# A change to a kernel

A Trainium2 kernel in Tile. Each change is traced through the code before it is run; then its result is given, and at the end why.

## The inputs

From the reference program:

~~~python
D_MODEL = 1024
BATCH = 1
SEQ = 256
DEPTH = 2
GRID_W = 64
EPS = 1e-6
NA_HEADS = 8
NA_HEAD_DIM = 64
NA_WIN_R = 8
NA_WIN_C = 16
NA_QCOLS = 16
NA_KCOLS = 2 * NA_WIN_C
GLA_HEADS = 4
GLA_DK = 64
GLA_DV = 128
GLA_GATE_RANK = 16
GLA_GATE_TAU = 16.0
GLA_CHUNK = 64
MLA_HEADS = 4
MLA_Q_RANK = 256
MLA_KV_RANK = 256
MLA_NOPE = 128
MLA_ROPE = 64
MLA_V = 128
MLA_QBLOCK = 128
ROPE_THETA = 10000.0
D_FF = 2816
N_BRANCH = 3
NA_W = NA_HEADS * NA_HEAD_DIM
GLA_QK_W = GLA_HEADS * GLA_DK
GLA_V_W = GLA_HEADS * GLA_DV
MLA_QK_HEAD = MLA_NOPE + MLA_ROPE
MLA_V_W = MLA_HEADS * MLA_V
IN_SPLITS = (NA_W, NA_W, NA_W,
             GLA_QK_W, GLA_QK_W, GLA_V_W, GLA_V_W, GLA_GATE_RANK, GLA_GATE_RANK,
             MLA_Q_RANK, MLA_KV_RANK, MLA_ROPE,
             N_BRANCH * D_MODEL)
D_IN = 6752
kernel_name = "hybrid_na_gla_mla_macaron_encoder"
~~~

The reference program's inputs, by name, type and shape:

~~~text
x: float32 [1, 256, 1024]
ffn1_norm: float32 [2, 1024]
ffn1_w1: float32 [2, 1024, 2816]
ffn1_w3: float32 [2, 1024, 2816]
ffn1_w2: float32 [2, 2816, 1024]
mix_norm: float32 [2, 1024]
w_in: float32 [2, 1024, 6752]
na_q_norm: float32 [2, 64]
na_k_norm: float32 [2, 64]
na_rpb: float32 [2, 8, 15, 31]
gla_gf_up: float32 [2, 16, 256]
gla_gf_bias: float32 [2, 256]
gla_gb_up: float32 [2, 16, 256]
gla_gb_bias: float32 [2, 256]
gla_out_norm: float32 [2, 128]
mla_cq_norm: float32 [2, 256]
mla_ckv_norm: float32 [2, 256]
mla_w_uq: float32 [2, 256, 768]
mla_w_ukv: float32 [2, 256, 1024]
mla_q_norm: float32 [2, 192]
mla_k_norm: float32 [2, 192]
w_br_na: float32 [2, 512, 1024]
w_br_gla: float32 [2, 512, 1024]
w_br_mla: float32 [2, 512, 1024]
w_out: float32 [2, 1024, 1024]
ffn2_norm: float32 [2, 1024]
ffn2_w1: float32 [2, 1024, 2816]
ffn2_w3: float32 [2, 1024, 2816]
ffn2_w2: float32 [2, 2816, 1024]
~~~

## The kernel

This version passes the check below. Parts that the changes do not touch are left out, as marked.

~~~python
import numpy as np
import concourse.bass as bass
import concourse.tile as tile
from concourse import mybir
F32 = mybir.dt.float32
F32R = mybir.dt.float32r
BF = mybir.dt.bfloat16
I32 = mybir.dt.int32
AF = mybir.ActivationFunctionType
ALU = mybir.AluOpType
AX = mybir.AxisListType
DEPTH = 2
D = 1024
SEQ = 256
DFF = 2816
NCH = DFF // 256
NB = DFF // 128
EPS = 1e-6
GATE0 = 416
GATEN = 408
SPLIT_AHEAD = 2
RAW_BUFS = 3
HL_BUFS = 4
S2_BUFS = 31
FIRST_R = 2
ROW = {}
_o = 0
for _n, _w in (("gn", 128), ("qn", 192), ("kn", 192), ("cq", 256), ("ckv", 256)):
    ROW[_n] = (_o, _o + _w)
    _o += _w
ROWN = _o
COL = {"naq": 0, "nak": 1, "gf": 2, "gb": 4}
COLN = 6
class Task:
    def __init__(self, gen, wait):
        self.gen, self.wait, self.done = gen, wait, False
def body(tc, T):
    nc = tc.nc
    from contextlib import ExitStack
    ctx = ExitStack()
    with ctx:
        ctx.enter_context(tc.manual_schedule())
        cst = ctx.enter_context(tc.tile_pool(name="cst", bufs=1))
        wp = ctx.enter_context(tc.tile_pool(name="wp", bufs=1))
        sp = ctx.enter_context(tc.tile_pool(name="sp", bufs=1))
        sm = ctx.enter_context(tc.tile_pool(name="sm", bufs=1))
        pp = ctx.enter_context(tc.tile_pool(name="pp", bufs=1, space=bass.MemoryType.PSUM))
        PE, ACT, DVE, POOL = nc.tensor, nc.scalar, nc.vector, nc.gpsimd
        def s2(shape=(128, 512), dt=F32):
            return sp.tile(list(shape), dt, name="s2", tag="s2", bufs=S2_BUFS)
        def small(n, dt=F32, tag="sm", bufs=24):
            return sm.tile([128, n], dt, name=tag, tag=tag, bufs=bufs)
        def bank(tag, bufs):
            return pp.tile([128, 512], F32, name=tag, tag=tag, bufs=bufs)
        acc_t = lambda: bank("acc", 4)
        tr_t = lambda: bank("ta", 4)
        at_t = lambda: bank("ta", 4)
        units = []
        for l in range(DEPTH):
            W = T["layers"][l]
            for c in range(NB):
                units.append((W["f1_w13"][c], 2048))
            for u in range(NCH):
                units.append((W["f1_w2"][u], 2048))
            def add(nm):
                for kh in range(2):
                    units.append((W["in_" + nm][kh], 2048))
            add("m")
            add("gr")
            add("r")
            units.append((W["uq"], 1536))
            add("nv")
            add("nq")
            units.append((W["ukv"], 2048))
            add("gv")
            add("nk")
            for j in range(2):
                units.append((W["in_qk"][j], 2048))
            for g in range(4):
                for kh in range(2):
                    units.append((W["in_g"][g, kh], 4 * GATEN))
            for h in range(2):
                for kh in range(2):
                    units.append((W["in_late"][h, kh], 2048))
            for b in ("na", "mla", "gla"):
                for h in range(2):
                    units.append((W["br_" + b][h], 2048))
            for u in range(4):
                units.append((W["out"][u], 2048))
            for c in range(NB):
                units.append((W["f2_w13"][c], 2048))
            for u in range(NCH):
                units.append((W["f2_w2"][u], 2048))
        NU = len(units)
        raws, hls = {}, {}
        st = {"dma": 0, "hi": 0, "lo": 0, "next": 0}
        def dma_to(i):
            while st["dma"] <= min(i, NU - 1):
                j = st["dma"]
                ap, F = units[j]
                r = wp.tile([128, 2048], F32, name="raw", tag="raw", bufs=RAW_BUFS)
                if j == 0:
                    for q in range(4):
                        nc.sync.dma_start(out=r[:, q * 512:q * 512 + 512], in_=ap[:, q * 512:q * 512 + 512])
                else:
                    nc.sync.dma_start(out=r[:, :F], in_=ap)
                raws[j] = r
                st["dma"] += 1
        def half(p):
            j, h = divmod(p, 2)
            F = units[j][1]
            return j, h, slice(h * F // 2, (h + 1) * F // 2)
        def emit_hi():
            j, h, sl = half(st["hi"])
            dma_to(j)
            if h == 0:
                hls[j] = wp.tile([128, 2, 2048], F32R, name="hl", tag="hl", bufs=HL_BUFS)
            ACT.activation(out=hls[j][:, 0, sl], in_=raws[j][:, sl], func=AF.Copy)
            st["hi"] += 1
        def emit_lo():
            j, h, sl = half(st["lo"])
            hl, r = hls[j], raws[j]
            DVE.tensor_tensor(out=hl[:, 1, sl], in0=r[:, sl], in1=hl[:, 0, sl].bitcast(F32), op=ALU.subtract)
            st["lo"] += 1
            if h == 1:
                del raws[j]
                dma_to(j + RAW_BUFS)
        def split_to(n):
            n = min(n, 2 * NU)
            while st["lo"] < n:
                if st["hi"] == st["lo"]:
                    emit_hi()
                emit_lo()
        def unit():
            i = st["next"]
            st["next"] += 1
            split_to(2 * i + 3)
            return hls[i]
        def fill():
            lim = 2 * min(st["next"] + SPLIT_AHEAD, NU)
            while st["lo"] < st["hi"]:
                emit_lo()
            for _ in range(2 if st["hi"] < lim - 1 else 1):
                if st["hi"] < lim:
                    emit_hi()
        tasks = []
        def step(tk):
            try:
                tk.wait = next(tk.gen) or 1
            except StopIteration:
                tk.done = True
                tasks.remove(tk)
        def tick(fill_last=False):
            if not fill_last:
                fill()
            for tk in list(tasks):
                if tk.done:
                    continue
                tk.wait -= 1
                if tk.wait <= 0:
                    step(tk)
            if fill_last:
                fill()
        def spawn(gen, wait=1):
            tk = Task(gen, wait)
            tasks.append(tk)
            return tk
        def finish(tk):
            while not tk.done:
                step(tk)
        x = cst.tile([128, 2, D], F32, name="x")
        idt = cst.tile([128, 128], F32, name="idt")
        xT = cst.tile([128, 2, 2, 8, 128], F32R, name="xT")
        gates = cst.tile([128, 2, 2048], F32, name="gates")
        rope = cst.tile([128, 2, 2, 64], F32, name="rope")
        am = cst.tile([128, 64], I32, name="am")
        aT = [cst.tile([128, 2, 2, 128], F32, name=f"aT{t}") for t in range(2)]
        gcol = cst.tile([128, 8], F32, name="gcol")
        mhalf = cst.tile([128, 16], F32, name="mhalf")
        ones = cst.tile([128, 1], F32, name="ones")
        zT = cst.tile([32, 2, 256], F32R, name="zT")
        def load_consts():
            nc.sync.dma_start(out=rope, in_=T["rope"])
            nc.sync.dma_start(out=am, in_=T["am"])
            for t in range(2):
                POOL.memset(aT[t], 0.0)
        def load_gain(ap):
            g = small(8, tag="gain", bufs=2)
            nc.sync.dma_start(out=g, in_=ap)
            return g
        params = {}
        def load_params(l):
            W = T["layers"][l]
            row = sp.tile([128, ROWN], F32, name="row", tag="row", bufs=1)
            nc.sync.dma_start(out=row, in_=W["row"].partition_broadcast(128))
            col = sp.tile([128, COLN], F32, name="col", tag="col", bufs=2)
            nc.sync.dma_start(out=col, in_=W["col"])
            gup = sp.tile([32, 512], F32, name="gup", tag="gup", bufs=1)
            nc.sync.dma_start(out=gup, in_=W["gup"])
            params[l] = (row, col, gup)
        def junk(n):
            return sp.tile([128, 512], BF, name="junk", tag="junk", bufs=1)[:, :n]
        def split_bank(ps, hi, lo, n=512):
            ACT.activation(out=hi, in_=ps, func=AF.Copy)
            DVE.tensor_tensor(out=lo, in0=ps, in1=hi.bitcast(F32), op=ALU.subtract)
        rs_x = {}
        rs_sq, rs_b, ss_x = {}, {}, {}
        def xdst(t, h):
            return [xT[:, t, w, 4 * h:4 * h + 4, :].rearrange("p k n -> p (k n)") for w in range(2)]
        def norm_task(t, h, G):
            sl = slice(h * 512, h * 512 + 512)
            if h == 0:
                ss_x[t] = small(2)
            yield 1
            ps = tr_t()
            for k in range(4):
                PE.transpose(ps[:, k * 128:(k + 1) * 128], x[:, t, h * 512 + k * 128:h * 512 + k * 128 + 128], idt)
            for k in range(4):
                kk = 4 * h + k
                ACT.activation(out=xT[:, t, 0, kk, :], in_=ps[:, k * 128:(k + 1) * 128], func=AF.Copy,
                               scale=G[:, kk:kk + 1])
            for k in range(4):
                kk = 4 * h + k
                DVE.scalar_tensor_tensor(out=xT[:, t, 1, kk, :], in0=ps[:, k * 128:(k + 1) * 128],
                                         scalar=G[:, kk:kk + 1], in1=xT[:, t, 0, kk, :].bitcast(F32),
                                         op0=ALU.mult, op1=ALU.subtract)
            ACT.activation(out=junk(512), in_=x[:, t, sl], func=AF.Square, accum_out=ss_x[t][:, h:h + 1])
            if h == 1:
                rs_tk[t] = spawn(rs_task(t))
        rs_tk = {}
        def rs_task(t):
            ss = ss_x[t]
            DVE.tensor_tensor(out=ss[:, 0:1], in0=ss[:, 0:1], in1=ss[:, 1:2], op=ALU.add)
            r = rs_x[t] = small(1)
            DVE.tensor_scalar(ss[:, 1:2], ss[:, 0:1], 1.0 / D, EPS, op0=ALU.mult, op1=ALU.add)
            POOL.tensor_tensor(out=r, in0=ss[:, 1:2], in1=mhalf[:, 0:1], op=ALU.pow)
            yield 1
            for count in (64, 256):
                q = rs_sq[t, count] = small(1)
                DVE.tensor_scalar(q, r, r, 1.0 / count, op0=ALU.mult, op1=ALU.mult)
        def rs_ready():
            for t in range(2):
                finish(rs_tk[t])
        def rs_bcast():
            rs_ready()
            ps = tr_t()
            for t in range(2):
                PE.transpose(ps[:, t * 128:t * 128 + 128], rs_x[t].to_broadcast([128, 128]), idt)
            o = rs_b["x"] = sp.tile([128, 256], F32, name="rsb", tag="rsb", bufs=1)
            ACT.activation(out=o, in_=ps[:, :256], func=AF.Copy)
        def start_first():
            POOL.memset(mhalf, -0.5)
            POOL.memset(ones, 1.0)
            ACT.activation(out=junk(1), in_=ones, func=AF.Copy)
            nc.scalar.dma_start(out=gcol, in_=T["gcol"])
            nc.gpsimd.dma_start(out=idt, in_=T["ident"])
            xr = [s2((128, 2, 256)) for _ in range(4)]
            for j in range(2):
                raws[j] = wp.tile([128, 2048], F32, name="raw", tag="raw", bufs=RAW_BUFS)
            for q in range(4):
                sl = slice(q * 512, q * 512 + 512)
                nc.sync.dma_start(out=xr[q], in_=T["xT"][:, 2 * q:2 * q + 2, :])
                nc.sync.dma_start(out=raws[0][:, sl], in_=units[0][0][:, sl])
            for p in range(2):
                sl = slice(p * 1024, p * 1024 + 1024)
                nc.sync.dma_start(out=raws[1][:, sl], in_=units[1][0][:, sl])
            st["dma"] = 2
            hl = hls[0] = wp.tile([128, 2, 2048], F32R, name="hl", tag="hl", bufs=HL_BUFS)
# ... lines 269 to 272 left out
            def part(acc, hl, ks, b):
                o = acc[b][:, :256].rearrange("p (t n) -> p t n", t=2)
                for k in ks:
                    a = k * 256 + b * 128
                    mm(o, hl[:, 0, a:a + 128], xT[:, :, 0, k, :], k == 0, False)
                    mm(o, hl[:, 0, a:a + 128], xT[:, :, 1, k, :], False, False)
                    mm(o, hl[:, 1, a:a + 128], xT[:, :, 0, k, :], False, k == 7)
            accs = [[at_t(), at_t()], [acc_t(), acc_t()]]
            raw0 = raws[0]
            for q in range(4):
                sl = slice(q * 512, q * 512 + 512)
                ks = (2 * q, 2 * q + 1)
                for k in ks:
                    ACT.activation(out=xT[:, :, 0, k, :], in_=xr[q][:, k % 2, :].rearrange("p (t n) -> p t n", t=2),
                                   func=AF.Copy, scale=gcol[:, k:k + 1])
                ACT.activation(out=hl[:, 0, sl], in_=raw0[:, sl], func=AF.Copy)
                for k in ks:
                    DVE.scalar_tensor_tensor(out=xT[:, :, 1, k, :],
                                             in0=xr[q][:, k % 2, :].rearrange("p (t n) -> p t n", t=2),
                                             scalar=gcol[:, k:k + 1], in1=xT[:, :, 0, k, :].bitcast(F32),
                                             op0=ALU.mult, op1=ALU.subtract)
                DVE.tensor_tensor(out=hl[:, 1, sl], in0=raw0[:, sl], in1=hl[:, 0, sl].bitcast(F32), op=ALU.subtract)
                for b in range(2):
                    part(accs[0], hl, ks, b)
            st["next"] = 2
            for p in range(2):
                split_to(3 + p)
                for b in range(2):
                    part(accs[1], hls[1], range(4 * p, 4 * p + 4), b)
                if p == 0:
                    split_to(4)
            split_to(6)
            for t in range(2):
                ss_x[t] = small(2)
                for h in range(2):
                    ACT.activation(out=junk(512), in_=x[:, t, h * 512:h * 512 + 512], func=AF.Square,
                                   accum_out=ss_x[t][:, h:h + 1])
            for t in range(2):
                rs_tk[t] = run(rs_task(t))
                step(rs_tk[t])
            return accs
        def X(hl, k, t):
            return xT[:, t, hl, k, :]
        def mm(out, lhsT, rhs, start, stop):
            PE.matmul(out=out, lhsT=lhsT, rhs=rhs, start=start, stop=stop, skip_group_check=True)
        def burst(acc, lh, hl, ks, t, N, start, stop, k0=0):
            n = len(ks)
            for i, k in enumerate(ks):
                a, b = (i + k0) * N, (i + k0 + 1) * N
                mm(acc, lh(0, k, t), hl[:, 0, a:b], start and i == 0, False)
                mm(acc, lh(0, k, t), hl[:, 1, a:b], False, False)
                mm(acc, lh(1, k, t), hl[:, 0, a:b], False, stop and i == n - 1)
        def run(g):
            return spawn(g)
        def drain(f, t, acc):
            g = f(t, acc)
            if g is None:
                return None
            return run(g)
        def dense8(N, evac, pre=None, between=None):
            tks = []
            if pre is not None:
                ua, ub = unit(), unit()
                for t in range(2):
                    for h in range(2):
                        finish(pre[t, h])
                    acc = acc_t()
                    burst(acc[:, :N], X, ua, range(4), t, N, True, False)
                    tick(t == 0)
                    burst(acc[:, :N], X, ub, range(4, 8), t, N, False, True)
                    tks.append(drain(evac, t, acc))
                    tick()
                return tks
            accs = [acc_t(), acc_t()]
            for kh in range(2):
                u = unit()
                for t in range(2):
                    if kh == 0 and between:
                        between(t)
                    burst(accs[t][:, :N], X, u, range(4 * kh, 4 * kh + 4), t, N, kh == 0, kh == 1)
                    if kh:
                        tks.append(drain(evac, t, accs[t]))
                    tick()
            return tks
        def wide_out(first, lhs, nu, done):
            accs = {}
            hold = []
            for u in range(nu):
                hl = unit()
                if u >= nu - 2:
                    hold.append((u, hl))
                    continue
                for t in range(2):
                    if u == 0:
                        accs[t] = (acc_t(), acc_t())
                    wide_burst(accs[t], lhs, u, hl, t, u == 0, False)
                    tick()
            for t in range(2):
                for h in range(2):
                    for u, hl in hold:
                        for kk in range(2):
                            a = kk * 1024 + h * 512
                            mm(accs[t][h], lhs(0, u, kk, t), hl[:, 0, a:a + 512], False, False)
                            mm(accs[t][h], lhs(0, u, kk, t), hl[:, 1, a:a + 512], False, False)
                            mm(accs[t][h], lhs(1, u, kk, t), hl[:, 0, a:a + 512], False, u == nu - 1 and kk == 1)
                    done(t, h, accs[t][h])
                    tick(True)
        def wide_burst(acc, lhs, u, hl, t, start, stop):
            for kk in range(2):
                s, e = start and kk == 0, stop and kk == 1
                for w in range(2):
                    for h in range(2):
                        mm(acc[h], lhs(0, u, kk, t), hl[:, w, kk * 1024 + h * 512:kk * 1024 + h * 512 + 512],
                           s and w == 0, False)
                for h in range(2):
                    mm(acc[h], lhs(1, u, kk, t), hl[:, 0, kk * 1024 + h * 512:kk * 1024 + h * 512 + 512], False, e)
        def ffn(norms, after, prefetch, first=None, out=None):
            uT = {}
            def tform(i, hl, t):
                acc = acc_t()
                burst(acc[:, :256], X, hl, range(8), t, 256, True, True)
                s = s2((128, 128))
                if not rs_tk[t].done and t not in rs_x:
                    step(rs_tk[t])
                ACT.activation(out=s, in_=acc[:, :128], func=AF.Silu, scale=rs_x[t])
                DVE.scalar_tensor_tensor(out=s, in0=acc[:, 128:256], scalar=rs_x[t], in1=s,
                                         op0=ALU.mult, op1=ALU.mult)
                return s
            def tr_task(us):
                ps = tr_t().rearrange("p (k t n) -> p k t n", k=2, t=2)
                for t in range(2):
                    for i in range(2):
                        PE.transpose(ps[:, i, t, :], us[i, t], idt)
                for i in range(2):
                    o = uT[i] = s2((128, 2, 256), F32R)
                    split_bank(ps[:, i].rearrange("p t n -> p (t n)"), o[:, 0, :], o[:, 1, :])
                return
                yield
            def fdrain(i, a, b=None):
                g = s2((128, 2, 256))
                rb = rs_b["x"]
                if b is None:
                    for j in range(2):
                        ACT.activation(out=g[:, j, :], in_=a[j][:, 256:], func=AF.Copy)
                        DVE.tensor_tensor(out=g[:, j, :], in0=a[j][:, :256], in1=g[:, j, :], op=ALU.add)
                    POOL.tensor_tensor(out=g, in0=g, in1=rb[:, None, :].to_broadcast([128, 2, 256]), op=ALU.mult)
                    yield 1
                else:
                    DVE.tensor_tensor(out=g[:, 0, :], in0=a, in1=rb, op=ALU.mult)
                    DVE.tensor_tensor(out=g[:, 1, :], in0=b, in1=rb, op=ALU.mult)
                ACT.activation(out=g[:, 0, :], in_=g[:, 0, :], func=AF.Silu)
                yield 1
                DVE.tensor_tensor(out=g[:, 0, :], in0=g[:, 0, :], in1=g[:, 1, :], op=ALU.mult)
                o = uT[i] = s2((128, 2, 256), F32R)
                ACT.activation(out=o[:, 0, :], in_=g[:, 0, :], func=AF.Copy)
                yield 1
                DVE.tensor_tensor(out=o[:, 1, :], in0=g[:, 0, :], in1=o[:, 0, :].bitcast(F32), op=ALU.subtract)
            def fform(i):
                hl = unit()
                acc = [(at_t() if first is not None and i == 3 else acc_t()) for _ in range(2)]
                for b in range(2):
                    o = acc[b].rearrange("p (w t n) -> p w t n", w=2, t=2)
                    for k in range(8):
                        a = k * 256 + b * 128
                        both = xT[:, :, :, k, :].rearrange("p t w n -> p w t n")
                        mm(o, hl[:, 0, a:a + 128], both, k == 0, False)
                        mm(o[:, 0], hl[:, 1, a:a + 128], xT[:, :, 0, k, :], False, k == 7)
                    if b == 0:
                        tick()
                if i == (FIRST_R if first is not None else 2):
                    rs_bcast()
                    if first is not None:
                        for j in range(2):
                            drains[j] = run(fdrain(j, first[j][0][:, :256], first[j][1][:, :256]))
                        for j, a in held:
                            drains[j] = run(fdrain(j, a))
                if "x" in rs_b:
                    drains[i] = run(fdrain(i, acc))
                else:
                    held.append((i, acc))
                tick()
            us, drains, held = {}, {}, []
            if first is None:
                h2 = [unit(), unit()]
                for t in range(2):
                    finish(norms[t, 0])
                    finish(norms[t, 1])
                    for i in range(2):
                        us[i, t] = tform(i, h2[i], t)
                        tick(t == 0)
                utr = spawn(tr_task(us), 2)
            for i in range(2, NB):
                fform(i)
                if i == 4:
                    prefetch()
                    if first is not None:
                        load_consts()
                    if first is None:
                        finish(utr)
            def lhs(hl, u, kk, t):
                if 2 * u + kk in drains:
                    finish(drains.pop(2 * u + kk))
                return uT[2 * u + kk][:, hl, t * 128:t * 128 + 128]
            def done(t, h, acc):
                w = 512 if out is None else 256
                for a in range(0, 512, w):
                    sl = slice(h * 512 + a, h * 512 + a + w)
                    DVE.scalar_tensor_tensor(out=x[:, t, sl], in0=acc[:, a:a + w], scalar=0.5, in1=x[:, t, sl],
                                             op0=ALU.mult, op1=ALU.add)
                    if out is not None:
                        nc.sync.dma_start(out=out[t * 128:(t + 1) * 128, sl], in_=x[:, t, sl])
                if out is None:
                    after(t, h)
            wide_out(True, lhs, NCH, done)
        def mixer(l, norms, after, prefetch):
            W = T["layers"][l]
            row, col, gup = params.pop(l)
            R = {k: row[:, a:b] for k, (a, b) in ROW.items()}
            gqk_na = small(1)
            DVE.scalar_tensor_tensor(out=gqk_na, in0=col[:, 0:1], scalar=0.125, in1=col[:, 1:2],
                                     op0=ALU.mult, op1=ALU.mult)
            sg, cn, rl, nqk, nav, gvt, ssr = {}, {}, {}, {}, {}, {}, {}
            def pow_(ss, n):
                r = small(n)
                POOL.tensor_tensor(out=r[:, :n], in0=ss[:, :n], in1=mhalf[:, :n], op=ALU.pow)
                return r
            def mean(ss, n, count, t=None):
                DVE.tensor_scalar(ss[:, :n], ss[:, :n], 1.0 / count if t is None else rs_sq[t, count], EPS,
                                  op0=ALU.mult, op1=ALU.add)
            def ev_gr(t, acc):
                s = sg[t] = s2()
                ACT.activation(out=s, in_=acc, func=AF.Silu, scale=rs_x[t])
                POOL.tensor_tensor(out=s.rearrange("p (h v) -> p h v", h=4),
                                   in0=s.rearrange("p (h v) -> p h v", h=4),
                                   in1=R["gn"][:, None, :].to_broadcast([128, 4, 128]), op=ALU.mult)
            def ev_m(t, acc):
                ss = small(2)
                for j in range(2):
                    ACT.activation(out=junk(256), in_=acc[:, j * 256:j * 256 + 256], func=AF.Square,
                                   accum_out=ss[:, j:j + 1])
                mean(ss, 2, 256, t)
# ... lines 514 to 516 left out
                c = cn[t] = s2()
                for j, nm in enumerate(("cq", "ckv")):
                    sl = slice(j * 256, j * 256 + 256)
                    DVE.scalar_tensor_tensor(out=c[:, sl], in0=acc[:, sl], scalar=r[:, j:j + 1], in1=R[nm],
                                             op0=ALU.mult, op1=ALU.mult)
            cT = {}
            def c_task(deps):
                for d in deps:
                    finish(d)
                yield 1
                for j in range(2):
                    ps = tr_t().rearrange("p (k t n) -> p k t n", k=2, t=2)
                    for t in range(2):
                        for k in range(2):
                            PE.transpose(ps[:, k, t, :], cn[t][:, j * 256 + k * 128:j * 256 + k * 128 + 128], idt)
                    hi, lo = s2(dt=F32R), s2(dt=F32R)
                    split_bank(ps.rearrange("p k t n -> p (k t n)"), hi, lo)
                    cT[j] = (hi, lo)
                    yield 1
            def ev_r(t, acc):
                r = rl[t] = small(96, tag="rl", bufs=2)
                DVE.tensor_scalar(r, acc[:, :96], rs_x[t], None, op0=ALU.mult)
                ACT.activation(out=gates[:, t, :GATE0], in_=acc[:, 96:512], func=AF.Copy, scale=rs_x[t])
                ssr[t] = small(1)
                ACT.activation(out=junk(64), in_=r[:, :64], func=AF.Square, accum_out=ssr[t])
            def ev_g(g):
                def f(t, acc):
                    a = GATE0 + g * GATEN
                    ACT.activation(out=gates[:, t, a:a + GATEN], in_=acc[:, :GATEN], func=AF.Copy, scale=rs_x[t])
                return f
# ... lines 547 to 561 left out
            def ev_copy(dst):
                def f(t, acc):
                    dst[t] = s2()
                    ACT.activation(out=dst[t], in_=acc, func=AF.Copy, scale=rs_x[t])
                return f
            def ev_v(t, acc):
                v = s2()
                ACT.activation(out=v, in_=acc, func=AF.Copy, scale=rs_x[t])
                yield 3
                for j in range(4):
                    if t == 0:
                        nav[j] = s2()
                    k0 = min(max(16 * j - 8, 0), 32)
                    for r in range(2):
                        nc.sync.dma_start(out=nav[j][64 * t + 32 * r:64 * t + 32 * r + 32, :],
                                            in_=v[64 * r + k0:64 * r + k0 + 32, :])
            yT = {}
            def normalise(P, sums):
                rs = small(2)
                DVE.reciprocal(rs, sums)
                for t in range(2):
                    (POOL if t else DVE).tensor_scalar(P[:, t, :], P[:, t, :], rs[:, t:t + 1], None, op0=ALU.mult)
            def p_trans(P):
                ps = tr_t().rearrange("p (b t n) -> p b t n", b=2, t=2)
                for t in range(2):
                    for b in range(2):
                        PE.transpose(ps[:, b, t, :], P[:, t, b * 128:b * 128 + 128], idt)
                hi, lo = s2((128, 2, 256), F32R), s2((128, 2, 256), F32R)
                split_bank(ps.rearrange("p b t n -> p b (t n)"), hi, lo)
                return hi, lo
            def ysplit(ps, key, j):
                hi, lo = s2(dt=F32R), s2(dt=F32R)
                split_bank(ps, hi, lo)
                yT[key, j] = (hi, lo)
            def four(src, base):
                ps = tr_t().rearrange("p (k t n) -> p k t n", k=2, t=2)
                for t in range(2):
                    for k in range(2):
                        a = base + k * 128
                        PE.transpose(ps[:, k, t, :], src[t][:, a:a + 128], idt)
                return ps.rearrange("p k t n -> p k (t n)")
            naT = {}
            def na_tr(nm, deps):
                for d in deps:
                    finish(d)
                yield 1
                for j in range(2):
                    ps = four([nqk[nm, 0], nqk[nm, 1]], j * 256)
                    o = naT[nm, j] = s2((128, 2, 256))
                    if nm == "q":
                        ACT.activation(out=o.rearrange("p k (c r) -> p k r c", r=4),
                                       in_=ps.rearrange("p k (r c) -> p k r c", r=4), func=AF.Copy, scale=gqk_na)
                    else:
                        DVE.tensor_copy(o, ps)
                    yield 1
            def na_chain(deps):
                for d in deps:
                    finish(d)
                bias = {}
                def bias_load(p):
                    if p < 4:
                        bias[p] = s2((128, 2, 2, 128))
                        nc.sync.dma_start(out=bias[p], in_=W["bias"][p])
# ... lines 625 to 627 left out
                for i in range(4 + 2):
                    if i < 4:
                        bias_load(i + 1)
                        q, k = naT["q", i // 2], naT["k", i // 2]
                        ps = [at_t()[:, :256].rearrange("p (g n) -> p g n", g=2) for _ in range(2)]
                        for g in range(2):
                            for s in range(2):
                                r = slice(s * 64, s * 64 + 64)
                                for jj in range(2):
                                    j = 2 * g + jj
                                    k0 = min(max(16 * j - 8, 0), 32)
                                    kj = k[r, i % 2, :].rearrange("p (r c) -> p r c", r=4)[:, :, k0:k0 + 32]
                                    o = ps[s][jj * 64:jj * 64 + 64, g, :].rearrange("p (r c) -> p r c", r=4)
                                    mm(o, q[r, i % 2, j * 64:j * 64 + 64], kj, True, True)
                        m, sm_ = small(4), small(4)
                        P = s2((128, 2, 2, 128))
# ... lines 644 to 651 left out
                        for s in range(2):
                            for g in range(2):
                                e = slice(2 * s + g, 2 * s + g + 1)
                                ACT.activation(out=P[:, s, g, :], in_=P[:, s, g, :], func=AF.Exp,
                                               bias=m[:, e], accum_out=sm_[:, e])
                    yield 1
                    if i >= 2:
                        p = i - 2
                        ps = at_t()
                        PT = PTs.pop(p)
                        for j in range(4):
                            for s in range(2):
                                h = 2 * p + s
                                o = ps[s * 64:s * 64 + 64, :256].rearrange("p (r c) -> p c r", r=4)
                                mm(o[:, 16 * j:16 * j + 16, :], nav[j][:, h * 64:h * 64 + 64],
                                   PT[:, s, j // 2, (j % 2) * 64:(j % 2) * 64 + 64], True, True)
                        if p % 2 == 0:
                            yT["na", p // 2] = (s2(dt=F32R), s2(dt=F32R))
                        hi, lo = yT["na", p // 2]
                        sl = slice((p % 2) * 256, (p % 2) * 256 + 256)
                        split_bank(ps[:, :256], hi[:, sl], lo[:, sl])
                    if i < 4:
                        rs = small(4)
                        DVE.reciprocal(rs, sums[i])
                        P4 = Ps[i].rearrange("p s g n -> p (s g) n")
                        POOL.tensor_tensor(out=P4, in0=P4, in1=rs[:, :, None].to_broadcast([128, 4, 128]), op=ALU.mult)
                    if 1 <= i < 5:
                        P = Ps.pop(i - 1)
                        ps = tr_t().rearrange("p (s g n) -> p s g n", s=2, g=2)
                        for s in range(2):
                            for g in range(2):
                                PE.transpose(ps[:, s, g, :], P[:, s, g, :], idt)
                        PT = PTs[i - 1] = s2((128, 2, 2, 128))
                        if i % 2:
                            ACT.activation(out=PT, in_=ps, func=AF.Copy)
                        else:
                            DVE.tensor_copy(PT, ps)
                    yield 1
            mq, mk, mv, mr = {}, {}, {}, {}
            def ev_uq(t, accs):
                ss = small(4)
                for h in range(4):
                    a = accs[h // 2]
                    ACT.activation(out=junk(192), in_=a[:, (h % 2) * 192:(h % 2) * 192 + 192], func=AF.Square,
                                   accum_out=ss[:, h:h + 1])
# ... lines 697 to 701 left out
                for h in range(4):
                    a, o = accs[h // 2], (h % 2) * 192
                    DVE.scalar_tensor_tensor(out=mq[t][:, h * 128:h * 128 + 128], in0=a[:, o:o + 128],
                                             scalar=r[:, h:h + 1], in1=R["qn"][:, :128], op0=ALU.mult, op1=ALU.mult)
                    DVE.scalar_tensor_tensor(out=mr[t][:, h, :], in0=a[:, o + 128:o + 192],
                                             scalar=r[:, h:h + 1], in1=R["qn"][:, 128:], op0=ALU.mult, op1=ALU.mult)
            def ev_ukv(t, accs):
                ss = small(4)
                for h in range(4):
                    a = accs[h // 2]
                    ACT.activation(out=junk(128), in_=a[:, (h % 2) * 256:(h % 2) * 256 + 128], func=AF.Square,
                                   accum_out=ss[:, h:h + 1])
# ... lines 714 to 717 left out
                for j in range(2):
                    v = accs[j].rearrange("p (h n) -> p h n", h=2)[:, :, 128:]
                    vh, vl = (a.rearrange("p (h n) -> p h n", h=4)[:, 2 * j:2 * j + 2, :] for a in mv[t])
                    ACT.activation(out=vh, in_=v, func=AF.Copy)
# ... lines 722 to 724 left out
                for h in range(4):
                    a, o = accs[h // 2], (h % 2) * 256
                    DVE.scalar_tensor_tensor(out=mk[t][:, h * 128:h * 128 + 128], in0=a[:, o:o + 128],
                                             scalar=r[:, h:h + 1], in1=R["kn"][:, :128], op0=ALU.mult, op1=ALU.mult)
                    DVE.scalar_tensor_tensor(out=mr[t][:, 4 + h, :], in0=rl[t][:, :64],
                                             scalar=r[:, h:h + 1], in1=R["kn"][:, 128:], op0=ALU.mult, op1=ALU.mult)
            def up_proj(j, N, ev, tks):
                hl = unit()
                def go(t):
                    accs = [at_t(), at_t()]
                    for c in range(2):
                        acc = accs[c]
                        for k in range(2):
                            a, b = k * 2 * N + c * N, k * 2 * N + c * N + N
# ... lines 739 to 742 left out
                            mm(acc[:, :N], xl, hl[:, 0, a:b], False, k == 1)
                    tks.append(drain(ev, t, accs))
                    tick()
                return go
            mT = {}
            def mla_chain(deps):
                for d in deps:
                    finish(d)
                tms = []
                for t in range(2):
                    r8 = mr[t]
                    tm = s2((128, 8, 64))
                    tms.append(tm)
                    sn = rope[:, t, 1, :]
                    POOL.tensor_tensor(out=tm[:, :, :32], in0=r8[:, :, 32:],
                                       in1=sn[:, None, :32].to_broadcast([128, 8, 32]), op=ALU.mult)
                    POOL.tensor_tensor(out=tm[:, :, 32:], in0=r8[:, :, :32],
                                       in1=sn[:, None, 32:].to_broadcast([128, 8, 32]), op=ALU.mult)
                yield 1
# ... lines 762 to 773 left out
                for nm in ("q", "k"):
                    ps = four(mrf, 0 if nm == "q" else 256)
                    hi, lo = mT[nm, "r"] = s2((128, 2, 256), F32R), s2((128, 2, 256), F32R)
                    split_bank(ps, hi, lo)
# ... lines 778 to 780 left out
                for i in range(2 + 2):
                    if i < 2:
                        ps = [at_t().rearrange("p (t n) -> p t n", t=2) for _ in range(2)]
                        for t in range(2):
                            tt = slice(t * 128, t * 128 + 128)
# ... lines 786 to 802 left out
                        for s in range(2):
                            h = 2 * i + s
                            P = Ps[h] = s2((128, 2, 256))
# ... lines 806 to 810 left out
                    if i >= 2:
                        p = i - 2
                        ps = at_t().rearrange("p (k n) -> p k n", k=2)
                        for s in range(2):
                            h = 2 * p + s
                            PT = PTs.pop(h)
# ... lines 817 to 888 left out
            def gla_chain(deps):
# ... lines 890 to 922 left out
                S = {}
# ... lines 924 to 1018 left out
            def sig_task():
                for q in range(4):
                    for t in range(2):
                        sl = slice(q * 512, q * 512 + 512)
                        ACT.activation(out=gates[:, t, sl], in_=gates[:, t, sl], func=AF.Sigmoid)
                        yield 1
            sig_tk = spawn(sig_task())
            late = {}
            def ev_late(h):
                def f(t, acc):
                    late[h, t] = s2()
                    ACT.activation(out=late[h, t], in_=acc, func=AF.Sigmoid, scale=rs_x[t])
                return f
# ... lines 1032 to 1056 left out
            def mix_task(h, t):
                m = mixed.pop((h, t))
                ps = tr_t()
                for k in range(4):
                    PE.transpose(ps[:, k * 128:k * 128 + 128], m[:, k * 128:k * 128 + 128], idt)
                split_bank(ps, *xdst(t, h))
                return
                yield
# ... lines 1065 to 1069 left out
            branch(2, "gla")
            def lhs(hl, u, kk, t):
                finish(mt[u // 2, t])
                return X(hl, 2 * u + kk, t)
            def done(t, h, acc):
                sl = slice(h * 512, h * 512 + 512)
                DVE.tensor_tensor(out=x[:, t, sl], in0=acc, in1=x[:, t, sl], op=ALU.add)
                after(t, h)
            wide_out(True, lhs, 4, done)
        def spawner(ap, into, params_of=None):
            G = []
            def f(t, h):
                into[t, h] = spawn(norm_task(t, h, G[0]), 1)
            def prefetch():
                G.append(load_gain(ap))
                if params_of is not None:
                    load_params(params_of)
            return f, prefetch
        first = start_first()
        n = None
        for l in range(DEPTH):
            W = T["layers"][l]
# ... lines 1092 to 1099 left out
def _tok(a):
    return np.ascontiguousarray(a)
def _k4(w):
    n = w.shape[1]
    return _tok(w.reshape(2, 4, 128, n).transpose(0, 2, 1, 3).reshape(2, 128, 4 * n))
def _kt(w, kk):
    k, n = w.shape
    return _tok(w.reshape(k // (128 * kk), kk, 128, n).transpose(0, 2, 1, 3).reshape(k // (128 * kk), 128, kk * n))
def _rel_index():
    j, q, p = np.arange(4)[:, None, None], np.arange(64)[:, None], np.arange(128)
    r, c = q % 4, 16 * j + q // 4
    k0 = np.clip(16 * j - 8, 0, 32)
    kr, kc = p // 32, k0 + p % 32
    c0 = np.clip(c - 8, 0, 48)
    ok = (kc >= c0) & (kc < c0 + 16)
    dr = np.broadcast_to(kr - r + 7, ok.shape)
    dc = np.clip(kc - c + 15, 0, 30)
    return dr, dc, ok
def _rope():
    half = 32
    import jax
    import jax.numpy as jnp
    with jax.default_device(jax.devices("cpu")[0]):
        inv = 10000.0 ** (-jnp.arange(half, dtype=jnp.float32) / half)
        ang = jnp.arange(SEQ, dtype=jnp.float32)[:, None] * inv[None, :]
        cos, sin = np.asarray(jnp.cos(ang)), np.asarray(jnp.sin(ang))
    a = np.stack([np.concatenate([cos, cos], 1), np.concatenate([-sin, sin], 1)], 1)
    return _tok(a.reshape(2, 128, 2, 64).transpose(1, 0, 2, 3)).astype(np.float32)
def layout(inp):
    A = {}
# ... lines 1130 to 1137 left out
    for l in range(DEPTH):
# ... lines 1139 to 1172 left out
        col[:, 0] = np.tile(inp["na_q_norm"][l], 2)
        col[:, 1] = np.tile(inp["na_k_norm"][l], 2)
# ... lines 1175 to 1184 left out
_OUTS = [((1, SEQ, D), "float32")]
def kernel(**inputs):
# ... lines 1187 to 1190 left out
    T = {"layers": [{} for _ in range(DEPTH)]}
    for name, a in arrays.items():
        ap = nc.dram_tensor("in_" + name, a.shape, mybir.dt.from_np(a.dtype), kind="ExternalInput").ap()
# ... lines 1194 to 1197 left out
    T["out"] = nc.dram_tensor("out_x", (SEQ, D), F32, kind="ExternalOutput").ap()
# ... lines 1199 to 1203 left out
~~~

## The check

Each version is built for the chip and then run in the instruction-level simulator with its race detector on. The run must end, and the outputs must be finite and agree with the reference within bounds. A version can fail by a data race, a semaphore race, a deadlock, NaN or inf, wrong values, a read of memory that it has not written, or a refusal by the build. The simulator fills memory that was never written with NaN and refuses most reads of bytes that still belong to an earlier tile. Tile gives a tile its slot at its first write; tiles of one tag take their slots in the order in which the code first writes them, while other ready work may be reordered; a deadlock over slots is found when the kernel is built. The race detector takes semaphore waits and drains, with what follows from them, as order. Queue order serves between TensorE's matmuls and transposes, except in the row-tile case below; on another engine it does not order a compute instruction's write after an earlier compute instruction's read, whatever the distance. It also counts as data races, when nothing orders them, two engines on one PSUM bank and 32-partition quadrant, reads included; two matmuls from different row tiles of one tiling mode into one bank and quadrant; and two Pool instructions in which different Q7 cores both read or both write the same 16 partitions, the cores being counted from each operand's start partition. A wait on an engine's compute instruction covers its earlier compute instructions. Most reads of SBUF or PSUM bytes last written under another tensor's name are refused, padding included.

## Change 1, to the kernel above

~~~diff
--- before.py
+++ after.py
@@ -22,7 +22,6 @@
 RAW_BUFS = 3
 HL_BUFS = 4
 S2_BUFS = 31
-FIRST_R = 2
 ROW = {}
 _o = 0
 for _n, _w in (("gn", 128), ("qn", 192), ("kn", 192), ("cq", 256), ("ckv", 256)):
@@ -314,7 +313,30 @@
         def X(hl, k, t):
             return xT[:, t, hl, k, :]
         def mm(out, lhsT, rhs, start, stop):
-            PE.matmul(out=out, lhsT=lhsT, rhs=rhs, start=start, stop=stop, skip_group_check=True)
+            return PE.matmul(out=out, lhsT=lhsT, rhs=rhs, start=start, stop=stop, skip_group_check=True).ins
+        HALF = (slice(0, 64), slice(64, 128))
+        dot = cst.tile([1, 4], F32, name="dot")
+        SYNC = mybir.DependencyInfo(mybir.DependencyClass.Sync, mybir.DependencyReason.DATA)
+        def duo(P, Q, between=None):
+            gate = {}
+            for second in (False, True):
+                for n, pair in enumerate(zip(*((Q, P) if second else (P, Q)))):
+                    last = [None, None]
+                    for i in range(len(pair[0][0])):
+                        for r in range(2):
+                            ops, start, stop = pair[r]
+                            out, lhsT, rhs = ops[i]
+                            last[r] = mm(out, lhsT[HALF[r]], rhs[HALF[r]], start and not second and i == 0,
+                                         stop and second and i == len(ops) - 1)
+                            if second and i == 0:
+                                tc.add_manual_dep(last[r], gate[n], SYNC, reason="the other row tile's run in this bank")
+                    if not second:
+                        g = POOL.memset(dot[:, n:n + 1], 0.0).ins
+                        for r in range(2):
+                            tc.add_manual_dep(g, last[r].name, SYNC, reason="both row tiles' runs")
+                        gate[n] = g.name
+                    if between is not None and not (second and n == len(P) - 1):
+                        between()
         def burst(acc, lh, hl, ks, t, N, start, stop, k0=0):
             n = len(ks)
             for i, k in enumerate(ks):
@@ -362,11 +384,12 @@
                 if u >= nu - 2:
                     hold.append((u, hl))
                     continue
-                for t in range(2):
-                    if u == 0:
+                if u == 0:
+                    for t in range(2):
                         accs[t] = (acc_t(), acc_t())
-                    wide_burst(accs[t], lhs, u, hl, t, u == 0, False)
-                    tick()
+                P, Q = (wide_runs(accs[t], lhs, u, hl, t) for t in range(2))
+                duo(*((Q, P) if u % 2 else (P, Q)), between=tick)
+                tick()
             for t in range(2):
                 for h in range(2):
                     for u, hl in hold:
@@ -377,15 +400,16 @@
                             mm(accs[t][h], lhs(1, u, kk, t), hl[:, 0, a:a + 512], False, u == nu - 1 and kk == 1)
                     done(t, h, accs[t][h])
                     tick(True)
-        def wide_burst(acc, lhs, u, hl, t, start, stop):
-            for kk in range(2):
-                s, e = start and kk == 0, stop and kk == 1
-                for w in range(2):
-                    for h in range(2):
-                        mm(acc[h], lhs(0, u, kk, t), hl[:, w, kk * 1024 + h * 512:kk * 1024 + h * 512 + 512],
-                           s and w == 0, False)
-                for h in range(2):
-                    mm(acc[h], lhs(1, u, kk, t), hl[:, 0, kk * 1024 + h * 512:kk * 1024 + h * 512 + 512], False, e)
+        def wide_runs(acc, lhs, u, hl, t):
+            runs = []
+            for h in range(2):
+                ops = []
+                for kk in range(2):
+                    sl = slice(kk * 1024 + h * 512, kk * 1024 + h * 512 + 512)
+                    for x_, w_ in ((0, 0), (0, 1), (1, 0)):
+                        ops.append((acc[h], lhs(x_, u, kk, t), hl[:, w_, sl]))
+                runs.append((ops, u == 0, False))
+            return runs
         def ffn(norms, after, prefetch, first=None, out=None):
             uT = {}
             def tform(i, hl, t):
@@ -429,7 +453,7 @@
                 DVE.tensor_tensor(out=o[:, 1, :], in0=g[:, 0, :], in1=o[:, 0, :].bitcast(F32), op=ALU.subtract)
             def fform(i):
                 hl = unit()
-                acc = [(at_t() if first is not None and i == 3 else acc_t()) for _ in range(2)]
+                acc = [(at_t() if i == 3 else acc_t()) for _ in range(2)]
                 for b in range(2):
                     o = acc[b].rearrange("p (w t n) -> p w t n", w=2, t=2)
                     for k in range(8):
@@ -439,19 +463,36 @@
                         mm(o[:, 0], hl[:, 1, a:a + 128], xT[:, :, 0, k, :], False, k == 7)
                     if b == 0:
                         tick()
-                if i == (FIRST_R if first is not None else 2):
+                if i == 2:
                     rs_bcast()
-                    if first is not None:
-                        for j in range(2):
-                            drains[j] = run(fdrain(j, first[j][0][:, :256], first[j][1][:, :256]))
-                        for j, a in held:
-                            drains[j] = run(fdrain(j, a))
-                if "x" in rs_b:
-                    drains[i] = run(fdrain(i, acc))
-                else:
-                    held.append((i, acc))
+                    for j in range(2):
+                        drains[j] = run(fdrain(j, first[j][0][:, :256], first[j][1][:, :256]))
+                drains[i] = run(fdrain(i, acc))
                 tick()
-            us, drains, held = {}, {}, []
+            def fform_pair(i):
+                runs, accs = [], []
+                for j in (i, i + 1):
+                    hl = unit()
+                    acc = [at_t() if i // 2 % 2 == 0 else acc_t() for _ in range(2)]
+                    accs.append(acc)
+                    runs.append([])
+                    for b in range(2):
+                        o = acc[b].rearrange("p (w t n) -> p w t n", w=2, t=2)
+                        ops = []
+                        for k in range(8):
+                            a = k * 256 + b * 128
+                            both = xT[:, :, :, k, :].rearrange("p t w n -> p w t n")
+                            ops.append((o, hl[:, 0, a:a + 128], both))
+                            ops.append((o[:, 0], hl[:, 1, a:a + 128], xT[:, :, 0, k, :]))
+                        runs[-1].append((ops, True, True))
+                duo(*runs, between=tick)
+                if i == 2:
+                    rs_bcast()
+                    finish(utr)
+                for j in range(2):
+                    drains[i + j] = run(fdrain(i + j, accs[j]))
+                tick()
+            us, drains = {}, {}
             if first is None:
                 h2 = [unit(), unit()]
                 for t in range(2):
@@ -460,15 +501,16 @@
                     for i in range(2):
                         us[i, t] = tform(i, h2[i], t)
                         tick(t == 0)
-                utr = spawn(tr_task(us), 2)
-            for i in range(2, NB):
-                fform(i)
+                utr = spawn(tr_task(us), 99)
+            if first is not None:
+                for i in (2, 3):
+                    fform(i)
+            for i in range(2 if first is None else 4, NB, 2):
+                fform_pair(i)
                 if i == 4:
                     prefetch()
                     if first is not None:
                         load_consts()
-                    if first is None:
-                        finish(utr)
             def lhs(hl, u, kk, t):
                 if 2 * u + kk in drains:
                     finish(drains.pop(2 * u + kk))
~~~

### Trace

1. The hunks, in order.
- `FIRST_R` is removed.
- `mm` returns its instruction. New: `HALF`, SBUF tile `dot` [1,4] in `cst`, `SYNC`, and `duo`, which issues matmuls on 64-row halves, with Pool memsets into `dot` as gates and manual Sync edges.
- `wide_out`: units `u < nu-2` go through `duo`, with P and Q swapped on odd `u`. It touches the four "acc" banks `accs[t][h]`.
- `wide_burst` becomes `wide_runs`: six ops per bank, start `u == 0`.
- `fform`: `at_t()` at `i == 3`.
- `fform` is simplified; new `fform_pair` takes two units and four banks, from "ta" or "acc"; `held` goes.
- `utr` waits 99 ticks; the loop steps by 2; `finish(utr)` moves into `fform_pair(2)`.

2. Operands. `lhsT[HALF[r]]` and `rhs[HALF[r]]` both start at partition 0 or 64, with K=64. The Trainium skill, "TensorE: Matmul & The Clock Gate", states that the row position of the tile matches the start partition of both operands, at 0/32/64/96, which these slices satisfy. Outputs stay within 512 fp32 columns of one bank. `dot[:, n:n+1]` with n at most 1 is in bounds, sits in SBUF, is only written, and lies on partition 0, so one Q7 core writes it. It is written repeatedly by Pool, a write after write that Tile tracks on the tile.

3. Arithmetic inside `duo`. First pass: rows 0-63 run `P[n]`, rows 64-127 run `Q[n]`. Second pass: rows 0-63 run `Q[n]`, rows 64-127 run `P[n]`. Each bank receives both halves of K. Start is `start and not second and i == 0`, once per bank, on the 512-column op; stop falls on the last op of the second pass. In `wide_out` only `u == 0` starts, and the held units still end the group. The sums equal the old ones.

4. Row tiles within one `duo`. The Trainium skill, "PSUM — Partial Sum Buffer", warns that different row tiles must not access one bank at the same time and that software must order them. Question: is the switch of tile on bank `P[n]` ordered? `gate[n]` waits on `last[0]` and `last[1]` of the first pass, and `add_manual_dep(last[r], gate[n], SYNC` makes the first matmul of each second-pass run wait on it. Later matmuls of the run follow in queue order in the same tile. Closed by those two edges.

5. Row tiles across `duo` calls in `wide_out`. At `u = 0`, P is `accs[0]`: its banks end on rows 64-127, and the `accs[1]` banks end on rows 0-63. At `u = 1` the call is `duo(Q, P)`: rows 0-63 begin on `accs[1]`, rows 64-127 on `accs[0]`, the same tile as last. It ends with rows 0-63 on `accs[0]`, where `u = 2` begins with rows 0-63. The alternation holds to `u = 8` (nu=11) and `u = 1` (nu=4). The held units use full 128-row matmuls, a different tiling mode, for which TensorE queue order serves.

6. Weight slots. `HL_BUFS = 4`. In `fform_pair(i)` units i and i+1 are live; `split_to(2*i+3)` after the second `unit()` writes i+2, and `fill` has `lim = 2*(next+2)` with next = i+2, reaching unit i+3. That is four slots. The ticks inside `duo` need only the slots of i-2 and i-1, whose matmuls are all issued. `dense8` with `ua, ub` has the same count, and the count itself fits.

7. PSUM slots, first ffn (`first` given). `start_first` holds ta×2 and acc×2. `fform(2)` takes acc×2 (four), `rs_bcast` takes a third ta and frees it. `fdrain` 0, 1, 2 step at the closing tick; every PSUM read of `fdrain` is in its first step. `fform(3)` takes ta×2 and drains at its tick. Pair 4: `4 // 2 % 2 == 0`, four ta, all with reads already issued. Pair 6 takes four acc, pair 8 four ta, and so on to pair 20 (ta). Each pair's drains step at `tick()` before the next pair. `wide_out` then takes four acc, free since pair 18. No cycle here.

8. PSUM slots, later ffn (`first is None`). `norm_task` frees its ta tiles in the same step; `tform` uses acc four times, each read at once. Pair 2: `2 // 2 % 2 == 1`, four acc. Then `rs_bcast()` and `finish(utr)` take one ta each, both evacuated at once. Fewer than 99 ticks pass (four, then three in `duo`), so `tr_task` runs exactly there and `uT[0]`, `uT[1]` are written long before `lhs`. `rs_b["x"]` is rewritten before `drains[2]` is spawned, and `rsb` (one buffer) had its old readers issued before this ffn. The closure `utr` is assigned before the call, and pair 2 never runs when `first` is given.

9. Order of allocation against first write. In a pair the tiles are created j0b0, j0b1, j1b0, j1b1 but first written j0b0, j1b0, j0b1, j1b1. Slots go at first write, and all four earlier holders have their reads issued, so any order succeeds. A new tile's first matmul waits on the old tile's release, which depends on all its accessors, including half-row writes.

10. "s2" slots. Live at the ffn's peak: 22 `uT` tiles plus two `g`. At pair 2 of a later ffn: four `us`, two `uT`, small. The ffn's peak of about 24 is under 31. The last pair's drains finish at the ticks inside the `duo` of `u = 0`; for the units that go through `duo`, `finish(drains.pop(...))` in `lhs` is now called while `wide_runs` builds its list, before the matmuls that read `uT`; `finish(mt[u // 2, t])` likewise. In the mixer, `mix_task` for both t now finishes before the unit's matmuls and uses ta only. The creation of `mt` in lines 1032-1056 is left out.

11. Queue cycles through the gate. The Pool memset waits on matmuls issued before it. Pool work issued earlier, such as `POOL.tensor_tensor(out=g, ...)` in `fdrain`, depends only on earlier code. Second-pass matmuls wait on gates issued earlier. Every edge points backward in program order under `manual_schedule`, so no wait closes a loop. In the gate call the first argument is the waiting instruction and the second the name it waits on, the same direction in both uses, and the named instruction exists at each call.

12. Removed waits. `held` only mattered when `"x"` was absent from `rs_b`; `fform(2)` now calls `rs_bcast` before any drain, as `FIRST_R = 2` did. `prefetch` and `load_consts` still run at `i == 4`, one unit later, well ahead of their readers in `after` and the mixer.

13. Forecast. No fault was found in values, slots or ordering. The riskiest new access is the second-pass matmul by the other row tile into a bank just written, closed by `tc.add_manual_dep(last[r], gate[n], SYNC, ...)`, and across units by `(Q, P) if u % 2 else (P, Q)`. The residual risk is how the builder treats the manual edges and the half-row float32r operands, on which the Trainium skill does not say more than step 2 used. The version is expected to pass.

Verdict before the run: it passes the check (chance of passing: 70 in 100).

### Result

The version passed the check. It also gave the right result on a Trainium2 chip.

## Why change 1 passed

A near version failed with a data race:

~~~text
PsumBankConflict: PSUM bank conflict (core 0): PE WRITE(acc_272) and the earlier PE WRITE(acc_272) both use PSUM bank 6, partitions 0-31, and nothing orders them: the earlier instruction is PE instruction #127 and engine PE is only synchronized with PE instructions through #0. PSUM collision: two Tensor Engine matmuls from different row tiles (stationary operands at SBUF partitions 0 and 64, tiling mode 64x128) write the same PSUM bank quadrant (partitions 0-127 and 0-127) without ordering. The PE array runs different row tiles of one tiling mode concurrently; on trn2 this is NRT error 1004 (PSUM_COLLISION) at 4 or more fp32 columns per matmul and silently wrong sums at 1-2 columns.
[cut]
~~~

From that version to this one (the hunks that bear on the fault; 3 others are left out):

~~~diff
--- before.py
+++ after.py
@@ -315,18 +314,28 @@
             return xT[:, t, hl, k, :]
         def mm(out, lhsT, rhs, start, stop):
-            PE.matmul(out=out, lhsT=lhsT, rhs=rhs, start=start, stop=stop, skip_group_check=True)
-        rows = (slice(0, 64), slice(64, 128))
+            return PE.matmul(out=out, lhsT=lhsT, rhs=rhs, start=start, stop=stop, skip_group_check=True).ins
+        HALF = (slice(0, 64), slice(64, 128))
+        dot = cst.tile([1, 4], F32, name="dot")
+        SYNC = mybir.DependencyInfo(mybir.DependencyClass.Sync, mybir.DependencyReason.DATA)
         def duo(P, Q, between=None):
-            def half(op, r, first, last):
-                out, lhsT, rhs, start, stop = op
-                mm(out, lhsT[rows[r]], rhs[rows[r]], start and first, stop and last)
-            for p, q in zip(P, Q):
-                half(p, 0, True, False)
-                half(q, 1, True, False)
-            if between is not None:
-                between()
-            for p, q in zip(P, Q):
-                half(p, 1, False, True)
-                half(q, 0, False, True)
+            gate = {}
+            for second in (False, True):
+                for n, pair in enumerate(zip(*((Q, P) if second else (P, Q)))):
+                    last = [None, None]
+                    for i in range(len(pair[0][0])):
+                        for r in range(2):
+                            ops, start, stop = pair[r]
+                            out, lhsT, rhs = ops[i]
+                            last[r] = mm(out, lhsT[HALF[r]], rhs[HALF[r]], start and not second and i == 0,
+                                         stop and second and i == len(ops) - 1)
+                            if second and i == 0:
+                                tc.add_manual_dep(last[r], gate[n], SYNC, reason="the other row tile's run in this bank")
+                    if not second:
+                        g = POOL.memset(dot[:, n:n + 1], 0.0).ins
+                        for r in range(2):
+                            tc.add_manual_dep(g, last[r].name, SYNC, reason="both row tiles' runs")
+                        gate[n] = g.name
+                    if between is not None and not (second and n == len(P) - 1):
+                        between()
         def burst(acc, lh, hl, ks, t, N, start, stop, k0=0):
             n = len(ks)
@@ -379,5 +388,6 @@
                     for t in range(2):
                         accs[t] = (acc_t(), acc_t())
-                duo(*(wide_burst(accs[t], lhs, u, hl, t, u == 0, False) for t in range(2)), between=tick)
+                P, Q = (wide_runs(accs[t], lhs, u, hl, t) for t in range(2))
+                duo(*((Q, P) if u % 2 else (P, Q)), between=tick)
                 tick()
             for t in range(2):
@@ -391,16 +401,14 @@
                     done(t, h, accs[t][h])
                     tick(True)
-        def wide_burst(acc, lhs, u, hl, t, start, stop):
-            ops = []
-            for kk in range(2):
-                s, e = start and kk == 0, stop and kk == 1
-                for w in range(2):
-                    for h in range(2):
-                        ops.append((acc[h], lhs(0, u, kk, t), hl[:, w, kk * 1024 + h * 512:kk * 1024 + h * 512 + 512],
-                                    s and w == 0, False))
-                for h in range(2):
-                    ops.append((acc[h], lhs(1, u, kk, t), hl[:, 0, kk * 1024 + h * 512:kk * 1024 + h * 512 + 512],
-                                False, e))
-            return ops
+        def wide_runs(acc, lhs, u, hl, t):
+            runs = []
+            for h in range(2):
+                ops = []
+                for kk in range(2):
+                    sl = slice(kk * 1024 + h * 512, kk * 1024 + h * 512 + 512)
+                    for x_, w_ in ((0, 0), (0, 1), (1, 0)):
+                        ops.append((acc[h], lhs(x_, u, kk, t), hl[:, w_, sl]))
+                runs.append((ops, u == 0, False))
+            return runs
         def ffn(norms, after, prefetch, first=None, out=None):
             uT = {}
@@ -453,20 +460,38 @@
                         a = k * 256 + b * 128
                         both = xT[:, :, :, k, :].rearrange("p t w n -> p w t n")
-                        ops[b].append((o, hl[:, 0, a:a + 128], both, k == 0, False))
-                        ops[b].append((o[:, 0], hl[:, 1, a:a + 128], xT[:, :, 0, k, :], False, k == 7))
-                duo(*ops, between=tick)
-                if i == (FIRST_R if first is not None else 2):
+                        mm(o, hl[:, 0, a:a + 128], both, k == 0, False)
+                        mm(o[:, 0], hl[:, 1, a:a + 128], xT[:, :, 0, k, :], False, k == 7)
+                    if b == 0:
+                        tick()
+                if i == 2:
                     rs_bcast()
-                    if first is not None:
-                        for j in range(2):
-                            drains[j] = run(fdrain(j, first[j][0][:, :256], first[j][1][:, :256]))
-                        for j, a in held:
-                            drains[j] = run(fdrain(j, a))
-                if "x" in rs_b:
-                    drains[i] = run(fdrain(i, acc))
-                else:
-                    held.append((i, acc))
+                    for j in range(2):
+                        drains[j] = run(fdrain(j, first[j][0][:, :256], first[j][1][:, :256]))
+                drains[i] = run(fdrain(i, acc))
                 tick()
-            us, drains, held = {}, {}, []
+            def fform_pair(i):
+                runs, accs = [], []
+                for j in (i, i + 1):
+                    hl = unit()
+                    acc = [at_t() if i // 2 % 2 == 0 else acc_t() for _ in range(2)]
+                    accs.append(acc)
+                    runs.append([])
+                    for b in range(2):
+                        o = acc[b].rearrange("p (w t n) -> p w t n", w=2, t=2)
+                        ops = []
+                        for k in range(8):
+                            a = k * 256 + b * 128
+                            both = xT[:, :, :, k, :].rearrange("p t w n -> p w t n")
+                            ops.append((o, hl[:, 0, a:a + 128], both))
+                            ops.append((o[:, 0], hl[:, 1, a:a + 128], xT[:, :, 0, k, :]))
+                        runs[-1].append((ops, True, True))
+                duo(*runs, between=tick)
+                if i == 2:
+                    rs_bcast()
+                    finish(utr)
+                for j in range(2):
+                    drains[i + j] = run(fdrain(i + j, accs[j]))
+                tick()
+            us, drains = {}, {}
             if first is None:
                 h2 = [unit(), unit()]
~~~

The rule is in the message and in the Trainium skill, "PSUM — Partial Sum Buffer", which agree: matmuls from different row tiles of one tiling mode must not write one bank and quadrant unordered. That TensorE queue order does not separate them is stated by the check.

In the near version, `duo` ran `half(p, 0, True, False)` into a bank and later `half(p, 1, False, True)` into the same bank, with nothing but other matmuls and `between()` in the gap. That matches "partitions 0 and 64, tiling mode 64x128". The message names only `acc_272` and #127. The pair is likely in `fform(2)`, where that version called `duo(*ops, between=tick)`: the printed lines of `start_first` issue 96 matmuls and the first pass 32 more, 128 in all, so #127 falls at the end of that pass.

In the passing version `fform(2)` and `fform(3)` issue full 128-row matmuls through `mm`, so a pair there is gone with its row tiles. `fform_pair` and `wide_out` still switch row tile on every bank that `duo` writes. That switch is protected by a Pool memset into `dot` that waits on both `last[r]`, and by `tc.add_manual_dep(last[r], gate[n], SYNC, ...)` on the first matmul of each second-pass run. `wide_runs` makes each run cover one bank, so one gate per `n` suffices. Between units no gate exists; `(Q, P) if u % 2 else (P, Q)` lets each bank resume on the row tile that last wrote it. A version with gates but no swap was not run.

The trace in hindsight. Steps 4 and 5 decided it: the gate edges inside `duo` and the swap across units. One count is false. Step 8 says "four, then three in `duo`"; the four ticks come before `spawn(tr_task(us), 99)`, so three pass before `finish(utr)`. The conclusion stands. Step 11 assumed the direction of the `add_manual_dep` arguments; the run without a race or deadlock bears it out. The doubt of step 13 about half-row float32r operands is settled by the build and the right result on the chip. Step 10 rested partly on the left-out creation of `mt`.

To carry over. When a change splits a matmul's K rows into row tiles that accumulate in one PSUM bank, list for each bank every point where the writing row tile changes, including across loop trips. Each such point within one tiling mode needs a wait or an explicit drain (here a wait through a Pool memset, with Sync edges on both sides of it), or an order that keeps the bank on the same row tile.
